# A change to a kernel

A Trainium2 kernel in raw Bass. Each change is traced through the code before it is run; then its result is given, and at the end why.

## The inputs

From the reference program:

~~~python
D_MODEL = 1024
BATCH = 1
SEQ = 512
DEPTH = 2
MEM_LEN = 256
D_FF = 2816
CONV_CH = 256
CONV_W = 31
SC_CH = 256
SC_W = 3
N_HEADS = 8
HEAD_DIM = 64
ATT_W = N_HEADS * HEAD_DIM
IDX_HEADS = 4
IDX_DIM = 64
TOPK_MAX = 256
Q_BLOCK = 128
ROPE_THETA = 10000.0
XA_HEADS = 4
XA_DIM = D_MODEL // XA_HEADS
MIX_W = CONV_CH + SC_CH + ATT_W
SPLIT_SIZES = (CONV_CH, CONV_CH,
               SC_CH, SC_CH, SC_CH,
               ATT_W, ATT_W, ATT_W,
               IDX_HEADS * IDX_DIM, IDX_DIM, IDX_HEADS)
N_IN = sum(SPLIT_SIZES)
SPLIT_POINTS = tuple(int(v) for v in np.cumsum(SPLIT_SIZES)[:-1])
IDX_SCALE = (IDX_HEADS ** -0.5) * (IDX_DIM ** -0.5)
EPS = 1e-6
MLA_HEADS = 4
MLA_NOPE = 128
MLA_ROPE = 64
MLA_V = 128
MLA_Q_RANK = 384
MLA_KV_RANK = 256
MLA_ROPE_BASE = 10000.0
GLA_HEADS = 4
GLA_DK = 32
GLA_DV = 64
GLA_GATE_RANK = 16
GLA_GATE_NORM = 16.0
GLA_CHUNK = 64
RET_HEADS = 4
RET_DK = 32
RET_DV = 64
RET_CHUNK = 64
RET_ROPE_BASE = 10000.0
D_IN = sum(IN_SIZES)
def setup_inputs(seed=0):
    out = dict(first_inputs(seed))
    for name, value in second_inputs(seed + 1).items():
        if name != "x":
            out[name + "_2"] = value
    return out
def setup_inputs(seed=0):
    import zlib
    import numpy as np
    out = dict(_drawn_inputs(seed))
    spreads = {}
    factors = {'ffn1_norm': 3.982,
     'conf_ln_g': 4.667,
     'conf_ln_b': 3.669,
     'xa_norm': 8.0,
     'mem_norm': 8.0,
     'ffn2_norm': 3.561,
     'final_norm': 3.674,
     'mla_q_norm_2': 6.896,
     'mla_out_norm_2': 9.217,
     'gla_b_gate_2': 8.0,
     'gla_out_norm_2': 21.883,
     'ret_out_norm_2': 33.301,
     'ffn_norm_2': 3.228,
     'ffn_conv_b_2': 4.66,
     'final_norm_2': 21.581}
    for name, (base, spread) in spreads.items():
        noise = np.random.default_rng([zlib.crc32(name.encode()), seed]).standard_normal(out[name].shape)
        drawn = base * np.exp(spread * noise) if base else spread * noise
        out[name] = __import__('jax').numpy.asarray(drawn.astype(out[name].dtype))
    for name, factor in factors.items():
        out[name] = (out[name] * factor).astype(out[name].dtype)
    return out
~~~

## The kernel

This version passes the check below. Parts that the changes do not touch are left out, as marked.

~~~python
import numpy as np
import concourse.bass as bass
from concourse import mybir
F32 = mybir.dt.float32
F32R = mybir.dt.float32r
I32 = mybir.dt.int32
U8 = mybir.dt.uint8
ACT = mybir.ActivationFunctionType
ALU = mybir.AluOpType
AXX = mybir.AxisListType.X
P = 128
S = 512
T = S // P
D = 1024
KD = D // P
L = 2
F = 2816
KF = F // P
M = 256
MT = M // P
A = KD * P
KH = KF // 2
DN = KH * P
HEADS = 8
IDXH = 4
TOPK = 128
CONVW = 31
# ... lines 28 to 43 left out
LEAD = 2
# ... lines 45 to 53 left out
        self.sem, self.per_layer, self.lead = sem, per_layer, lead
# ... lines 55 to 59 left out
        self.half = layer * (per_layer // 2) + i + (stack_start + c) // 2
        self.slot = c % 2
def program(nc, x_in, mem_in, pos_in, par1, par2, convpar, consts, masks, gate_w,
            gu1, dn1, widx, mid, gu2, dn2, mix2, up2, dn3, y_out):
    leads = []
    def sig(name, per_layer, lead=0):
        s = Signal(nc.alloc_semaphore(name), per_layer, lead)
        if lead:
            leads.append((s.sem, lead))
        return s
    start = (nc.sbuf_base + 63) // 64 * 64
    arena = nc.alloc_sbuf_tensor("arena", [P, (nc.sbuf_usable_end - start) // 4 - 32], F32)
    top = [start]
    def place(name, shape, dt=F32, at=None):
        where = top[0] if at is None else at
        t = nc.alloc_sbuf_tensor_at(name, [P] + list(shape), dt, offset=where)
        if at is None:
            top[0] += (int(np.prod(shape)) * (1 if dt == U8 else 4) + 31) // 32 * 32
            assert top[0] <= nc.sbuf_usable_end, (name, top[0], nc.sbuf_usable_end)
        return t
    x = place("x", [KD, S])
    hh_at = top[0]
    hh = place("h_hi", [KD, S], F32R)
    yf_at = top[0]
    hl = place("h_lo", [KD, S], F32R)
    yf = place("branch_out", [KD, S], at=yf_at)
    raw = place("w_raw", [2, DN])
    wh = place("w_hi", [2, DN], F32R)
    wl = place("w_lo", [2, DN], F32R)
# ... lines 89 to 91 left out
    ident = place("ident", [P])
    causal = place("causal", [S])
    cols = place("cols", [4])
    p1 = place("params1", [NPAR1])
    p2 = place("params2", [NPAR2])
    st = place("stats", [3, 48])
    sq_at = top[0]
    sq = place("squares", [2, S])
# ... lines 100 to 105 stand in the diff
    small = place("small", [4, 4])
    cpar = place("conv_par", [KF, 4])
    rt = dg[:, :, :, :].rearrange("p b e c -> p (b e c)")[:, 0:3 * S].rearrange("p (n s) -> p n s", n=3)
    region = top[0]
    ah = place("act_hi", [KF, S], F32R)
    al = place("act_lo", [KF, S], F32R)
    after_act = top[0]
    top[0] = keep1 = (nc.sbuf_usable_end - 64 - 4 * (2 * S + KD * M)) // 32 * 32
# ... lines 114 to 117 left out
    top[0] = region
# ... lines 119 to 122 left out
    qk_swap = place("qk_swap", [KD, S], at=qk_hi_at)
    qk_raw = place("qk_raw", [KD, S], at=qk_lo_at)
# ... lines 125 to 129 left out
    ix_swap = place("ix_swap", [3, S], at=v_at)
    ix_raw = place("ix_raw", [3, S], at=v_at + 3 * S * 4)
    bias = place("bias", [1280])
    best = place("best", [8])
    widx_tok = place("w_idx", [16])
# ... lines 135 to 147 stand in the diff
    pt_lo = [place(f"probsT_lo{e}", [T, S], F32R) for e in range(2)]
    assert top[0] <= keep1
    top[0] = region
    mh_hi = place("mem_hi", [KD, M], F32R)
    mh_lo = place("mem_lo", [KD, M], F32R)
    mf = place("mem_scaled", [2, M])
    km_hi = place("kmem_hi", [KD, M], F32R)
    km_lo = place("kmem_lo", [KD, M], F32R)
# ... lines 156 to 164 left out
    top[0] = region
# ... lines 166 to 191 left out
    top[0] = ret_at_byte
# ... lines 193 to 196 left out
    top[0] = max(top[0], ret_end)
# ... lines 198 to 208 left out
    top[0] = branch_at
# ... lines 210 to 222 left out
    bank = [banks[:, i, :] for i in range(8)]
    class Ring:
        raw_in = [nc.alloc_semaphore("ring_raw_in0"), nc.alloc_semaphore("ring_raw_in1")]
        hi = nc.alloc_semaphore("ring_hi")
        split = nc.alloc_semaphore("ring_split")
        done = nc.alloc_semaphore("ring_done")
# ... lines 229 to 239 left out
    class NormSems:
        sq = sig("norm_squared", 0)
        sum = sig("norm_summed", 0, LEAD)
# ... lines 243 to 248 left out
        lo = sig("norm_lo", 0, LEAD)
# ... lines 250 to 261 left out
    memnorm = Norm(KD, 0, 0, 0, tiles=MT)
    N1, N2 = 4 * KD, 2 * KD + 3 + 2
    ffn1norm, mixnorm, xanorm, ffn2norm = [Norm(KD, 1 + i, KD * (1 + i), KD * i, 4, N1) for i in range(4)]
    finalnorm = Norm(KD, 1 + 4 * L, KD + N1 * L, 0)
    attnorm, cqnorm, cknorm, ffn3norm = [
        Norm(k, 2 + 4 * L + i, 2 * KD + N1 * L + before, N1 * L + before, 4, N2)
        for i, (k, before) in enumerate([(KD, 0), (3, KD), (2, KD + 3), (KD, KD + 5)])]
    endnorm = Norm(KD, 2 + 8 * L, 2 * KD + (N1 + N2) * L, 0)
    class FfnSems:
        conv = sig("ffn_conv", 0)
# ... lines 272 to 284 left out
    class AttentionSems:
        score = sig("att_score", 0)
# ... lines 287 to 310 left out
    ffn1, ffn2, ffn3 = Ffn("ffn1", ffn1norm, 0, 2), Ffn("ffn2", ffn2norm, 1, 2), Ffn("ffn3", ffn3norm, 2 * L, 1)
# ... lines 312 to 318 stand in the diff
    logit, relu, score = sig("logit_ps", 12), sig("relu", 12, LEAD), sig("idx_score", 12, LEAD)
# ... lines 320 to 324 left out
    glu, conv1 = sig("glu", 3), sig("conv1", 2 * CONVW)
# ... lines 326 to 357 left out
    def par1_at(group, k):
        return p1[:, group * KD + k:group * KD + k + 1]
    CW0 = 5 * KD
    CB0, LG0, LB0, SC0 = CW0 + 2 * CONVW, CW0 + 2 * CONVW + 2, CW0 + 2 * CONVW + 4, CW0 + 2 * CONVW + 6
    FIN1 = SC0 + 6
    QN0, KN0, MO0, GB0, GO0, RO0, FN0 = KD, KD + 3, KD + 5, KD + 9, KD + 10, KD + 12, KD + 14
# ... lines 364 to 366 left out
    def mm3(pe, out, w_hi, w_lo, m_hi, m_lo, start, stop):
        pe.matmul(out, w_hi, m_hi, start=start, stop=False, skip_group_check=True)
        pe.matmul(out, w_hi, m_lo, start=False, stop=False, skip_group_check=True)
        return pe.matmul(out, w_lo, m_hi, start=False, stop=stop, skip_group_check=True)
# ... lines 371 to 384 left out
        def at(c, i=0):
# ... lines 386 to 401 left out
        def at(c, i=0):
# ... lines 403 to 412 left out
    def swap_halves(act, dst, src, half, sem):
        for b in range(0, P, 2 * half):
            act.dma_start(dst[b:b + half], src[b + half:b + 2 * half]).then_inc(sem, 16)
            act.dma_start(dst[b + half:b + 2 * half], src[b:b + half]).then_inc(sem, 16)
    def norm_act_squares(act, n, l, src, ready, width=S):
        for k in range(n.k):
            ready(act, k)
            act.wait_ge(n.sum.sem, n.sum(l, max(k - 1, 0)))
            act.activation(sq[:, k % 2, 0:width], src(k), ACT.Square).then_inc(n.sq.sem, 1)
# ... lines 422 to 424 left out
    def norm_act_hi(act, n, l, hi_dst, width=S):
# ... lines 426 to 440 stand in the diff
            .then_inc(n.inv.sem, 1)
        v.wait_ge(n.inv.sem, n.inv(l, 1))
        v.reciprocal(st[:, 1, 0:n.tiles], st[:, 0, 0:n.tiles]).then_inc(n.inv.sem, 1)
    def refine_root(v, root, square, tmp, sem, done):
        v.tensor_tensor(tmp, root, root, ALU.mult).then_inc(sem, 1)
        v.wait_ge(sem, done + 1)
        v.scalar_tensor_tensor(tmp, tmp, -0.5, square, ALU.mult, ALU.mult).then_inc(sem, 1)
        v.wait_ge(sem, done + 2)
        v.scalar_tensor_tensor(root, tmp, 1.5, root, ALU.add, ALU.mult).then_inc(sem, 1)
        v.wait_ge(sem, done + 3)
# ... lines 451 to 456 left out
    def norm_dve_scale(v, n, l, src, gain, hi_dst, lo_dst, plain_dst=None, width=S):
        v.wait_ge(n.spread.sem, n.spread(l, 2))
        def lo(k):
            v.wait_ge(n.hi.sem, n.hi(l, k + 1))
            v.tensor_tensor(lo_dst(k), hf[:, k % 2, 0:width], f32(hi_dst(k)), ALU.subtract).then_inc(n.lo.sem, 1)
        for k in range(n.k):
            if plain_dst is None:
                v.wait_ge(n.lo.sem, n.lo(l, max(k - 1, 0)))
            out = hf[:, k % 2, 0:width] if plain_dst is None else plain_dst(k)
            if gain is None:
                v.tensor_tensor(out, src(k), bank[7][:, 0:width], ALU.mult).then_inc(n.scaled.sem, 1)
# ... lines 468 to 474 left out
    def norm_pe_totals(pe, n, l):
        pe.wait_ge(n.sum.sem, n.sum(l, n.k))
# ... lines 477 to 484 left out
    def norm_act(act, n, l, src, ready, hi_dst=None, width=S):
        norm_act_squares(act, n, l, src, ready, width)
        norm_act_root(act, n, l)
# ... lines 488 to 494 stand in the diff
    def norm_pe(pe, n, l):
# ... lines 496 to 499 left out
    def hh_tile(k):
        return hh[:, k, :]
    def hl_tile(k):
        return hl[:, k, :]
    def column_tile(pe, ch, out, k_tiles, m_hi, m_lo, first=0, ready=None):
# ... lines 505 to 511 left out
    def landed(pe, ch):
        pe.wait_ge(Ring.split, ch.n + 1 + LEAD)
    def products_done(eng, ch):
        eng.wait_ge(Ring.done, ch.n + 1 + LEAD)
    def ffn_pe(pe, f, l, at):
# ... lines 517 to 526 left out
        with pe.Fori(0, KD // 2) as i:
            for s in range(2):
                pe.wait_ge(f.x.sem, f.x(l, i * 2 + (s - 1)))
                for half in range(2):
                    ch = at(2 * KF + half, i * 2 + s)
                    landed(pe, ch)
                    pe.wait_ge(f.act_lo.sem, f.act_lo(l, KH * (half + 1)))
# ... lines 534 to 537 left out
                    mm.then_inc(Ring.done, 1)
    def ffn_act(act, f, l, at, ready, conv):
        norm_act(act, f.norm, l, x_tile, ready, hh_tile)
        with act.Fori(0, KF // 2) as i:
            for s in range(2):
                tile = i * 2 + s
                if conv:
                    products_done(act, at(0, tile))
                    act.wait_ge(f.act.sem, f.act(l, i * 2 + (s - 1)))
                    act.activation(cv[:, s, 0:S], bank[s][:, :], ACT.Identity, bias=cpar[:, bass.ds(tile, 1), 3],
                                   scale=cpar[:, bass.ds(tile, 1), 2]).then_inc(f.conv.sem, 1)
                    act.wait_ge(f.conv.sem, f.conv(l, tile * 3 + 3))
                    act.activation(sg[:, s, :], cv[:, s, 0:S], ACT.Silu).then_inc(f.silu.sem, 1)
                else:
                    products_done(act, at(0, tile))
                    act.wait_ge(f.act.sem, f.act(l, i * 2 + (s - 1)))
# ... lines 554 to 560 stand in the diff
                tile = i * 2 + s
                if conv:
                    for lag in (1, 2):
                        v.wait_ge(f.conv.sem, f.conv(l, tile * 3 + lag))
                        v.scalar_tensor_tensor(cv[:, s, lag:S], bank[s][:, 0:S - lag],
                                               cpar[:, bass.ds(tile, 1), 2 - lag], cv[:, s, lag:S],
                                               ALU.mult, ALU.add).then_inc(f.conv.sem, 1)
                products_done(v, at(1, tile))
                v.wait_ge(f.silu.sem, f.silu(l, tile + 1))
                v.wait_ge(f.act_hi.sem, f.act_hi(l, i * 2 + (s - 1)))
                v.tensor_tensor(af[:, s, :], sg[:, s, :], bank[2 + s][:, :], ALU.mult).then_inc(f.act.sem, 1)
# ... lines 572 to 581 stand in the diff
            if s < a.items:
                pe.wait_ge(freed.sem, freed(l, s - NB + 1))
                emit_score(s // T, s % T, bank[score_banks[s % NB]]).then_inc(a.score.sem, 1)
# ... lines 585 to 621 left out
    def attention_dve(v, a, l, scale, score_banks, bias_of, key_tiles, t_hi, t_lo, emit_y):
        for s in range(a.items + AHEAD + LAG + 3):
# ... lines 624 to 653 left out
            if emit_y is not None and s >= T + AHEAD + LAG + 2 and (s - AHEAD - LAG - 2) % T == 0:
# ... lines 655 to 658 left out
        return lambda c, i=0: Chunk(0, C1, l, c, i)
    def mid_chunk(l, m):
# ... lines 661 to 666 stand in the diff
        return slice(64 * (h % 2), 64 * (h % 2) + 64)
# ... lines 668 to 671 left out
    def kv_parts(i):
        if i < 8:
            return km_hi[:, i, :], km_lo[:, i, :], M
        half, mt = (i - 8) // 2, (i - 8) % 2
# ... lines 676 to 678 left out
    def mix1_pe(pe, l):
        norm_pe(pe, mixnorm, l)
        def tile(j, ready=None):
            ch = mid_chunk(l, tile_chunk(j))
            landed(pe, ch)
            pe.wait_ge(evicted.sem, evicted(l, j - 1))
# ... lines 685 to 699 stand in the diff
            r, q = head_rows(h), slice(t * P, (t + 1) * P)
            n = (t + 1) * P
            pe.wait_ge(rope1.sem, rope1(l, 15))
# ... lines 703 to 710 stand in the diff
            landed(pe, ch)
            for kk in range(2):
                for t in range(T):
                    rows = slice(t * P, (t + 1) * P)
                    mm = mm3(pe, bank[4 + t][:, :], hh[:, 2 * c + kk, rows], hl[:, 2 * c + kk, rows],
# ... lines 716 to 722 stand in the diff
        for k in range(2):
            mm = pe.matmul(bank[2][:, :], ones[:, :], acc[:, k, :], start=(k == 0), stop=(k == 1))
        mm.then_inc(ln_mean.sem, 1)
        for k in range(2):
            pe.wait_ge(ln_sq.sem, ln_sq(l, k + 1))
            mm = pe.matmul(bank[3][:, :], ones[:, :], sq[:, k, :], start=(k == 0), stop=(k == 1))
        mm.then_inc(ln_var.sem, 1)
        pe.wait_ge(rope1.sem, rope1(l, 55))
        pe.wait_ge(evicted.sem, evicted(l, 21))
# ... lines 732 to 753 left out
    def xat_pe(pe, l):
# ... lines 755 to 767 left out
        for half in range(2):
            if half == 1:
                pe.wait_ge(kv_lo.sem, kv_lo(l, 8))
            for c in range(4):
                ch = mid_chunk(l, MEMV_CHUNK + 4 * half + c)
                landed(pe, ch)
                for kk in range(2):
                    for mt in range(MT):
                        rows = slice(mt * P, (mt + 1) * P)
# ... lines 777 to 780 left out
        for d in range(KD):
# ... lines 782 to 784 left out
            column_tile(pe, ch, bank[d % 2][:, :], KD, hh_tile, hl_tile,
                        ready=lambda k: pe.wait_ge(xanorm.lo.sem, xanorm.lo(l, k + 1))).then_inc(Ring.done, 1)
# ... lines 787 to 803 left out
        for d in range(KD):
# ... lines 805 to 807 left out
            column_tile(pe, ch, bank[d % 2][:, :], KD, hh_tile, hl_tile).then_inc(Ring.done, 1)
# ... lines 809 to 842 stand in the diff
            act.activation(hh[:, 2 + k, :], yb[:, k, :], ACT.Copy).then_inc(yab_hi.sem, 1)
        for k in range(2):
            act.wait_ge(ln_dev.sem, ln_dev(l, k + 1))
            act.activation(sq[:, k, :], acc[:, k, :], ACT.Square).then_inc(ln_sq.sem, 1)
        act.wait_ge(ln_inv.sem, ln_inv(l, 2))
        act.activation(aval[:, 0, :], asig[:, 1, :], ACT.Sqrt).then_inc(ln_rstd.sem, 1)
        act.wait_ge(par1_in.sem, par1_in(l, 16))
        for k in range(2):
            act.wait_ge(ln_y.sem, ln_y(l, k + 1))
            act.activation(acc[:, k, :], acc[:, k, :], ACT.Silu, bias=p1[:, LB0 + k:LB0 + k + 1],
                           scale=p1[:, LG0 + k:LG0 + k + 1]).then_inc(ya.sem, 1)
            act.wait_ge(ya.sem, ya(l, k + 1))
            act.activation(hh[:, k, :], acc[:, k, :], ACT.Copy).then_inc(yab_hi.sem, 1)
        act.wait_ge(yab_lo.sem, yab_lo(l, 4))
        def out_hi(h):
            r = head_rows(h)
            act.activation(hh[r, 4 + h // 2, :], bank[4 + h % 2][r, :], ACT.Copy).then_inc(dsa.y_hi.sem, 1)
        attention_act(act, dsa, l, 64 ** -0.5, None, causal_tiles, pt_hi, out_hi)
    def xat_act(act, l):
        for k in range(KD):
            act.wait_ge(mscaled.sem, mscaled(l, k + 1))
            act.activation(mh_hi[:, k, :], mf[:, k % 2, :], ACT.Copy).then_inc(mhi.sem, 1)
        norm_act_squares(act, xanorm, l, x_tile, lambda a, k: a.wait_ge(out1_x.sem, out1_x(l, k + 1)))
# ... lines 866 to 877 left out
        for d in range(KD):
            products_done(act, mid_chunk(l, XQ_CHUNK + d))
            act.activation(qx_hi[:, d, :], bank[d % 2][:, :], ACT.Copy).then_inc(qx_hi_s.sem, 1)
# ... lines 881 to 885 left out
    def rotate(v, raw_tile, swapped, cos, sin, tmp, hi, lo, sem, n, ready):
        v.tensor_tensor(tmp[:, 0, :], raw_tile, cos, ALU.mult).then_inc(sem, 1)
        ready()
        v.tensor_tensor(tmp[:, 1, :], swapped, sin, ALU.mult).then_inc(sem, 1)
        v.wait_ge(sem, n + 2)
        v.tensor_tensor(tmp[:, 2, :], tmp[:, 0, :], tmp[:, 1, :], ALU.add).then_inc(sem, 1)
# ... lines 892 to 894 left out
        return v.tensor_tensor(lo, tmp[:, 2, :], f32(hi), ALU.subtract)
    def mix1_dve(v, l):
        norm_dve(v, mixnorm, l, x_tile, lambda k: par1_at(1, k), hh_tile, hl_tile)
        v.wait_ge(tab_sin, 2)
        def rope(j):
            hi = ix_hi[:, j, :] if j < 3 else qk_hi[:, j - 3, :]
# ... lines 901 to 910 stand in the diff
            t, h = 1 + i // IDXH, i % IDXH
            n = (t + 1) * P
            w = widx_tok[:, 4 * t + h:4 * t + h + 1]
            v.wait_ge(relu.sem, relu(l, i + 1))
            if h == 0:
                v.tensor_scalar(dsa_bias(t), rbuf[:, i % 2, 0:n], w, None, ALU.mult).then_inc(score.sem, 1)
            else:
                v.wait_ge(score.sem, score(l, i))
                v.scalar_tensor_tensor(dsa_bias(t), rbuf[:, i % 2, 0:n], w, dsa_bias(t), ALU.mult, ALU.add)\
                    .then_inc(score.sem, 1)
        v.wait_ge(score.sem, score(l, 12))
        for t in range(1, T):
            diag = bias[:, BIAS_AT[t] + t * P:BIAS_AT[t] + (t + 1) * P]
            v.tensor_tensor(diag, diag, causal[:, 3 * P:S], ALU.add).then_inc(cut.sem, 1)
# ... lines 925 to 935 left out
        v.tensor_scalar(dsa_bias(0), causal[:, 3 * P:S], 1.0, None, ALU.mult).then_inc(bias_s.sem, 1)
        v.wait_ge(topk.sem, topk(l, 3 * 2 * ROUNDS))
# ... lines 938 to 964 stand in the diff
        v.wait_ge(scin.sem, scin(l, 2))
        for lag in range(3):
            for k in range(2):
                w = p1[:, SC0 + 2 * (2 - lag) + k:SC0 + 2 * (2 - lag) + k + 1]
                if lag == 0:
                    v.tensor_scalar(yb[:, k, :], cgate[:, k, :], w, None, ALU.mult).then_inc(scconv.sem, 1)
                else:
                    v.wait_ge(scconv.sem, scconv(l, 2 * lag + k - 1))
                    v.scalar_tensor_tensor(yb[:, k, lag:S], cgate[:, k, 0:S - lag], w, yb[:, k, lag:S],
                                           ALU.mult, ALU.add).then_inc(scconv.sem, 1)
        v.wait_ge(scconv.sem, scconv(l, 6))
        for k in range(2):
            v.tensor_tensor(yb[:, k, :], yb[:, k, :], bgate[:, k, :], ALU.mult).then_inc(yb_s.sem, 1)
        for k in range(2):
            v.wait_ge(yab_hi.sem, yab_hi(l, k + 1))
            v.wait_ge(yb_s.sem, yb_s(l, k + 1))
            v.tensor_tensor(hl[:, 2 + k, :], yb[:, k, :], f32(hh[:, 2 + k, :]), ALU.subtract).then_inc(yab_lo.sem, 1)
        v.wait_ge(ln_mean.sem, ln_mean(l, 1))
        v.wait_ge(conv1.sem, conv1(l, 2 * CONVW))
# ... lines 984 to 989 left out
        v.reciprocal(asig[:, 1, :], asig[:, 0, :]).then_inc(ln_inv.sem, 1)
        v.wait_ge(ln_rstd.sem, ln_rstd(l, 1))
        refine_root(v, aval[:, 0, :], asig[:, 0, :], asig[:, 1, :], ln_inv.sem, ln_inv(l, 2))
        for k in range(2):
            v.tensor_tensor(acc[:, k, :], acc[:, k, :], aval[:, 0, :], ALU.mult).then_inc(ln_y.sem, 1)
        for k in range(2):
            v.wait_ge(yab_hi.sem, yab_hi(l, 3 + k))
            v.tensor_tensor(hl[:, k, :], acc[:, k, :], f32(hh[:, k, :]), ALU.subtract).then_inc(yab_lo.sem, 1)
# ... lines 998 to 1005 left out
    def xat_dve(v, l):
# ... lines 1007 to 1009 left out
        for k in range(KD):
            v.wait_ge(mlo.sem, mlo(l, max(k - 1, 0)))
            v.tensor_scalar(mf[:, k % 2, :], memn[:, k, :], par1_at(3, k), None, ALU.mult).then_inc(mscaled.sem, 1)
# ... lines 1013 to 1022 stand in the diff
            v.tensor_tensor(lo, kv_bank(i)[:, 0:n], f32(hi), ALU.subtract).then_inc(kv_lo.sem, 1)
        for i in range(4):
            kv(i)
        norm_dve_inverse(v, xanorm, l)
        norm_dve_diagonals(v, xanorm, l)
        for i in range(4, 8):
            kv(i)
        norm_dve_scale(v, xanorm, l, x_tile, lambda k: par1_at(2, k), hh_tile, hl_tile)
# ... lines 1031 to 1036 left out
        def out_lo(h):
            for e in range(2):
                v.wait_ge(xat.y_hi.sem, xat.y_hi(l, 2 * h + e + 1))
# ... lines 1040 to 1048 stand in the diff
        return j if j < 11 else j + 4
    VZ_CHUNK, U_CHUNK, OUT2_CHUNK = 11, 19, 24
# ... lines 1051 to 1069 left out
    def mix2_pe(pe, l):
        norm_pe(pe, attnorm, l)
        def tile(j):
            ch = mix2_chunk(l, z_chunk(j))
            landed(pe, ch)
            pe.wait_ge(z_ev.sem, z_ev(l, j - 1))
            column_tile(pe, ch, bank[j % 2][:, :], KD, hh_tile, hl_tile,
                        ready=lambda k: pe.wait_ge(attnorm.lo.sem, attnorm.lo(l, k + 1))).then_inc(Ring.done, 1)
# ... lines 1078 to 1084 left out
        for c in range(4):
            ch = mix2_chunk(l, VZ_CHUNK + c)
            landed(pe, ch)
            for kk in range(2):
                for t in range(T):
                    rows = slice(t * P, (t + 1) * P)
# ... lines 1091 to 1121 left out
        for lv in range(LEVELS):
            pe.wait_ge(lev_q.sem, lev_q(l, 2 * (lv + 1)))
            for a in range(T):
                n = lv * T + a
                pe.wait_ge(lev_at.sem, lev_at(l, n - 1))
                rows = slice(a * P, (a + 1) * P)
# ... lines 1128 to 1150 left out
        ch = mix2_chunk(l, U_CHUNK + 3)
# ... lines 1152 to 1156 left out
        ch = mix2_chunk(l, U_CHUNK + 4)
        landed(pe, ch)
        pe.wait_ge(u_lo.sem, u_lo(l, 6))
        for t in range(T):
            rows = slice(t * P, (t + 1) * P)
# ... lines 1162 to 1180 left out
        for k in range(KD):
            pe.wait_ge(hs_sq.sem, hs_sq(l, k + 1))
            for t in range(T):
                rows = slice(t * P, (t + 1) * P)
# ... lines 1185 to 1209 left out
    def mix2_act(act, l):
        norm_act(act, attnorm, l, x_tile, lambda a, k: a.wait_ge(ffn3.x.sem, ffn3.x(l, k + 1 - KD)), hh_tile)
        def evict(j):
            products_done(act, mix2_chunk(l, z_chunk(j)))
            dst = (glr[:, :], gqk[:, 0, :], gqk[:, 1, :], rqk[:, 0, :], rqk[:, 1, :], kr_raw[:, :], cq[:, 0, :],
                   cq[:, 1, :], cq[:, 2, :], ckv[:, 0, :], ckv[:, 1, :], gates[:, 0, :], gates[:, 1, :],
                   gates[:, 2, :], gates[:, 3, :])[j]
            act.activation(dst, bank[j % 2][:, :], ACT.Silu if j >= 11 else ACT.Copy).then_inc(z_ev.sem, 1)
# ... lines 1218 to 1267 left out
        for i in range(14):
            products_done(act, u_chunk(l, i))
            dst = qr_raw[:, i - 4, :] if i in (4, 5) else u_parts(i)[0]
# ... lines 1271 to 1291 left out
    def mix2_dve(v, l):
# ... lines 1293 to 1295 left out
        v.tensor_scalar(zb[:, 0, :], bank[7][:, :], p2[:, GB0:GB0 + 1], None, ALU.add).then_inc(gk_dve.sem, 1)
# ... lines 1297 to 1300 left out
        for e in range(2):
# ... lines 1302 to 1307 left out
            v.tensor_tensor(rqk[:, e, :], rt[:, 0, :], rt[:, 1, :], ALU.add).then_inc(rrope.sem, 1)
# ... lines 1309 to 1313 left out
        v.scalar_tensor_tensor(zb[:, 0, :], zb[:, 0, :], 0.0, zb[:, 1, :], ALU.min, ALU.subtract)\
# ... lines 1315 to 1322 stand in the diff
            v.wait_ge(ret_ps.sem, ret_ps(l, b + 1))
# ... lines 1324 to 1381 left out
        for i in range(14):
            hi, lo = u_parts(i)
# ... lines 1384 to 1409 left out
        for k in range(KD):
            if k + 1 < KD:
                diagonals(k + 1)
            gain = p2[:, out_gain(k):out_gain(k) + 1]
            v.wait_ge(hs_bc.sem, hs_bc(l, k + 1))
            v.wait_ge(hs_hi.sem, hs_hi(l, k - 1))
            v.scalar_tensor_tensor(hf[:, k % 2, :], yf[:, k, :], gain, bank[2 + k % 2][:, :], ALU.mult, ALU.mult)\
                .then_inc(hs_n.sem, 1)
            v.wait_ge(hs_n.sem, hs_n(l, k + 1))
            if k >= 4:
                v.tensor_tensor(hf[:, k % 2, :], hf[:, k % 2, :], gates[:, k - 4, :], ALU.mult).then_inc(hs_g.sem, 1)
# ... lines 1421 to 1429 stand in the diff
        return lambda c, i=0: Chunk(0, C1, l, 61 + MIX1_CHUNKS + c, i)
    def ffn3_at(l):
        return lambda c, i=0: Chunk(L * C1, C2, l, MIX2_CHUNKS + c, i)
    CONST_LOADS = 7
    with nc.Block() as block:
        @block.sync
        def _(sp):
            sp.dma_start(x[:, :, :], x_in).then_inc(x_in_sem, 16)
            sp.dma_start(memn[:, :, :], mem_in).then_inc(x_in_sem, 16)
            for dst, c0, c1 in ((ident[:, :], *CONST["ident"]), (causal[:, :], *CONST["causal"]),
                                (halfcol[:, :], *CONST["halfcol"]), (cols[:, :], *CONST["cols"])):
                sp.dma_start(dst, consts[:, c0:c1]).then_inc(consts_in, 16)
# ... lines 1442 to 1446 left out
            with sp.Fori(0, L) as l:
                sp.wait_ge(ffn1.norm.hi.sem, ffn1.norm.hi(l, 0))
                sp.dma_start(p1[:, :], par1[l, :, :]).then_inc(par1_in.sem, 16)
# ... lines 1450 to 1479 left out
        def _(act):
# ... lines 1481 to 1483 left out
            for e in range(2):
                act.wait_ge(tab, 17)
                act.activation((cos1, sin1)[e][:, :], rt[:, 2, :] if e == 0 else rbuf[:, 0, :], ACT.Sin)\
                    .then_inc(tab_sin, 1)
            with act.Fori(0, L) as l:
                ffn_act(act, ffn1, l, ffn1_at(l), lambda a, k: a.wait_ge(ffn2.x.sem, ffn2.x(l, k + 1 - KD)), False)
                mix1_act(act, l)
                xat_act(act, l)
                ffn_act(act, ffn2, l, ffn2_at(l), lambda a, k: a.wait_ge(wo_x.sem, wo_x(l, k + 1)), False)
# ... lines 1493 to 1500 stand in the diff
        def _(v):
            v.memset(ones[:, :], 1.0).then_inc(setup, 1)
# ... lines 1503 to 1508 stand in the diff
                steps[0] += 1
                ins.then_inc(tab, 1)
                v.wait_ge(tab, steps[0])
            pos, ang, turns = rt[:, 0, :], rt[:, 2, :], rbuf[:, 0, :]
            step(v.tensor_copy(pos, rt[:, 1, :].bitcast(I32)))
            step(v.tensor_scalar(ang, pos, cols[:, 0:1], None, ALU.mult))
            step(v.tensor_scalar(turns, ang, 1.0 / (2 * PI), ROUND, ALU.mult, ALU.add))
            step(v.tensor_scalar(turns, turns, -ROUND, None, ALU.add))
            for part in TWO_PI_PARTS:
                step(v.scalar_tensor_tensor(ang, turns, -part, ang, ALU.mult, ALU.add))
            over = rbuf[:, 1, :]
# ... lines 1520 to 1522 left out
            step(v.tensor_scalar(ang, ang, PI / 2, None, ALU.add))
            step(v.tensor_tensor(ang, ang, over, ALU.add))
# ... lines 1525 to 1543 stand in the diff
            pe.wait_ge(led, len(leads))
            pe.wait_ge(setup, 2)
            pe.wait_ge(consts_in, 16 * CONST_LOADS)
            norm_pe(pe, memnorm, 0)
            with pe.Fori(0, L) as l:
                ffn_pe(pe, ffn1, l, ffn1_at(l))
# ... lines 1550 to 1596 left out
def layouts(inputs):
    a = {k: np.asarray(v) for k, v in inputs.items()}
    def rows(m):
        return m.reshape(-1, P, m.shape[-1]).transpose(1, 0, 2)
    def col_chunks(w):
        k, n = w.shape[0] // P, w.shape[1] // P
        return w.reshape(k, P, n, P).transpose(2, 1, 0, 3).reshape(n, P, k * P)
    def value_chunks(w):
        k = w.shape[0] // P
        return w.reshape(k // 2, 2, P, S).transpose(0, 2, 1, 3).reshape(k // 2, P, 2 * S)
    def gate_up(g, u):
        return np.concatenate([np.stack([col_chunks(g[l]), col_chunks(u[l])], axis=1).reshape(2 * KF, P, A)
                               for l in range(L)])
    def down(w):
        return np.concatenate([col_chunks(w[l]).reshape(KD, P, 2, DN).transpose(0, 2, 1, 3).reshape(2 * KD, P, DN)
                               for l in range(L)])
    def pieces(w, sizes):
        return np.split(w, np.cumsum(sizes)[:-1], axis=1)
    def columns(*vectors):
        return np.concatenate([v.reshape(-1, P).T for v in vectors], axis=1)
    mid, widx, par1 = [], [], []
    for l in range(L):
# ... lines 1619 to 1626 stand in the diff
        par1.append(columns(a["ffn1_norm"][l], a["mix_norm"][l], a["xa_norm"][l], a["mem_norm"][l], a["ffn2_norm"][l],
                            a["conf_dw"][l].reshape(-1), a["conf_dw_b"][l], a["conf_ln_g"][l], a["conf_ln_b"][l],
# ... lines 1629 to 1672 left out
~~~

## The check

Each version is built for the chip and then run in the instruction-level simulator with its race detector on. The run must end, and the outputs must be finite and agree with the reference within bounds. A version can fail by a data race, a semaphore race, a deadlock, NaN or inf, wrong values, a read of memory that it has not written, or a refusal by the build. The simulator fills memory that was never written with NaN and refuses most reads of bytes that still belong to an earlier tile. The race detector takes semaphore waits and drains, with what follows from them, as order. Queue order serves between TensorE's matmuls and transposes, except in the row-tile case below; on another engine it does not order a compute instruction's write after an earlier compute instruction's read, whatever the distance. It also counts as data races, when nothing orders them, two engines on one PSUM bank and 32-partition quadrant, reads included; two matmuls from different row tiles of one tiling mode into one bank and quadrant; and two Pool instructions in which different Q7 cores both read or both write the same 16 partitions, the cores being counted from each operand's start partition. A wait on an engine's compute instruction covers its earlier compute instructions. Most reads of SBUF or PSUM bytes last written under another tensor's name are refused, padding included.

## Change 1, to the kernel above

~~~diff
--- before.py
+++ after.py
@@ -100,6 +100,7 @@
     hf = place("scaled", [2, S])
     probs = place("probs", [4, S], at=sq_at)
     ssum = place("square_sum", [S])
+    widx_row = ssum
     dg = place("diagonals", [2, 8, P])
     one = place("one", [4])
     gate_cells = place("gate_cells", [7])
@@ -135,13 +136,14 @@
     conv_at = top[0]
     aval = place("a_val", [2, S])
     asig = place("a_sig", [2, S])
+    bgate_at = top[0]
     bgate = place("b_gate", [2, S])
     bh = place("b_h", [2, S])
     cgate = place("c_gate", [2, S])
-    rbuf = place("relu", [2, S], at=top[0])
     xpad = place("conv_in", [2, CONVW - 1 + S])
     acc = place("conv_acc", [2, S])
     yb = bh
+    rbuf = place("relu", [2, S], at=bgate_at)
     assert top[0] <= keep1 and after_act <= keep1
     top[0] = conv_at
     pt_hi = [place(f"probsT_hi{e}", [T, S], F32R) for e in range(2)]
@@ -312,7 +314,7 @@
     H1, O1 = HEADS + XH, HEADS + 2 * XH
     dsa, xat = Attention(HEADS, 1, (0, 0), (H1, O1)), Attention(XH, 2, (HEADS, HEADS), (H1, O1))
     mla = Attention(MH, 1, (H1 * L, O1 * L), (MH, MH))
-    widx_tok_s = sig("widx_tok", 1)
+    widx_row_s, widx_ps, widx_tok_s = sig("widx_row", 1), sig("widx_ps", 1), sig("widx_tok", 1)
     evicted = sig("proj_evicted", 21, LEAD)
     swap1 = [sig(f"swap1_{j}", 64) for j in range(11)]
     rope1 = sig("rope1", 11 * 5)
@@ -426,15 +428,23 @@
         for k in range(n.k):
             act.wait_ge(n.scaled.sem, n.scaled(l, k + 1))
             act.activation(hi_dst(k), hf[:, k % 2, 0:width], ACT.Copy).then_inc(n.hi.sem, 1)
+    def norm_dve_sum_tile(v, n, l, k, width=S):
+        v.wait_ge(n.sq.sem, n.sq(l, k + 1))
+        if k == 0:
+            v.tensor_scalar(ssum[:, 0:width], sq[:, 0, 0:width], 1.0, None, ALU.mult).then_inc(n.sum.sem, 1)
+        else:
+            v.wait_ge(n.sum.sem, n.sum(l, k))
+            v.tensor_tensor(ssum[:, 0:width], ssum[:, 0:width], sq[:, k % 2, 0:width], ALU.add)\
+                .then_inc(n.sum.sem, 1)
     def norm_dve_sum(v, n, l, width=S):
         for k in range(n.k):
-            v.wait_ge(n.sq.sem, n.sq(l, k + 1))
-            if k == 0:
-                v.tensor_scalar(ssum[:, 0:width], sq[:, 0, 0:width], 1.0, None, ALU.mult).then_inc(n.sum.sem, 1)
-            else:
-                v.wait_ge(n.sum.sem, n.sum(l, k))
-                v.tensor_tensor(ssum[:, 0:width], ssum[:, 0:width], sq[:, k % 2, 0:width], ALU.add)\
-                    .then_inc(n.sum.sem, 1)
+            norm_dve_sum_tile(v, n, l, k, width)
+    def add_tiles(v, add, n, l):
+        for d in range(KD):
+            add(d)
+            if d >= 1:
+                norm_dve_sum_tile(v, n, l, d - 1)
+        norm_dve_sum_tile(v, n, l, KD - 1)
     def norm_dve_inverse(v, n, l):
         v.wait_ge(n.spread.sem, n.spread(l, 1))
         v.tensor_scalar(st[:, 0, 0:n.tiles], bank[6][:, 0:n.tiles], 1.0 / (n.k * P), 1e-6, ALU.mult, ALU.add)\
@@ -488,7 +498,6 @@
         if hi_dst is not None:
             norm_act_hi(act, n, l, hi_dst, width)
     def norm_dve(v, n, l, src, gain, hi_dst=None, lo_dst=None, plain_dst=None, width=S):
-        norm_dve_sum(v, n, l, width)
         norm_dve_inverse(v, n, l)
         norm_dve_diagonals(v, n, l)
         norm_dve_scale(v, n, l, src, gain, hi_dst, lo_dst, plain_dst, width)
@@ -554,7 +563,7 @@
                     act.activation(sg[:, s, :], bank[s][:, :], ACT.Silu).then_inc(f.silu.sem, 1)
                 act.wait_ge(f.act.sem, f.act(l, tile + 1))
                 act.activation(ah[:, bass.ds(tile, 1), :], af[:, s, :], ACT.Copy).then_inc(f.act_hi.sem, 1)
-    def ffn_dve(v, f, l, at, gain, conv, half):
+    def ffn_dve(v, f, l, at, gain, conv, half, next_norm, next_l):
         norm_dve(v, f.norm, l, x_tile, gain, hh_tile, hl_tile)
         with v.Fori(0, KF // 2) as i:
             for s in range(2):
@@ -572,10 +581,11 @@
                 v.wait_ge(f.act_hi.sem, f.act_hi(l, tile + 1))
                 v.tensor_tensor(al[:, bass.ds(tile, 1), :], af[:, s, :], f32(ah[:, bass.ds(tile, 1), :]),
                                 ALU.subtract).then_inc(f.act_lo.sem, 1)
-        for d in range(KD):
+        def add(d):
             products_done(v, at(2 * KF + 1, d))
             v.scalar_tensor_tensor(x[:, d, :], bank[4 + d % 2][:, :], half, x[:, d, :], ALU.mult, ALU.add)\
                 .then_inc(f.x.sem, 1)
+        add_tiles(v, add, next_norm, next_l)
     def attention_pe(pe, a, l, emit_score, score_banks, freed, key_tiles, emit_out, emptied):
         NB = len(score_banks)
         for s in range(a.items + AHEAD + LAG + 1):
@@ -661,6 +671,7 @@
         return Chunk(0, C1, l, 61 + m)
     def tile_chunk(j):
         return j if j < 15 else j + 4
+    CONV_TILE, IDX_TILE, SHORT_TILE = 0, 4, 15
     V_CHUNK, OUT_CHUNK, MEMK_CHUNK, MEMV_CHUNK, XQ_CHUNK, XO_CHUNK = 15, 25, 33, 41, 49, 57
     IDX_SCALE = IDXH ** -0.5 * 64 ** -0.5
     def head_rows(h):
@@ -685,15 +696,19 @@
             column_tile(pe, ch, bank[j % 2][:, :], KD, hh_tile, hl_tile).then_inc(Ring.done, 1)
         ch = at1(l)(60)
         landed(pe, ch)
+        for k in range(KD):
+            pe.wait_ge(mixnorm.lo.sem, mixnorm.lo(l, k + 1))
+            mm = mm3(pe, bank[4][0:IDXH, :], wh[:, ch.slot, 4 * k:4 * k + 4], wl[:, ch.slot, 4 * k:4 * k + 4],
+                     hh[:, k, :], hl[:, k, :], k == 0, k == KD - 1)
+        mm.then_inc(Ring.done, 1)
+        for j in range(2):
+            tile(j)
+        pe.wait_ge(widx_row_s.sem, widx_row_s(l, 1))
         for t in range(T):
-            for k in range(KD):
-                if t == 0:
-                    pe.wait_ge(mixnorm.lo.sem, mixnorm.lo(l, k + 1))
-                rows = slice(t * P, (t + 1) * P)
-                mm = mm3(pe, bank[4][:, 4 * t:4 * t + 4], hh[:, k, rows], hl[:, k, rows],
-                         wh[:, ch.slot, 4 * k:4 * k + 4], wl[:, ch.slot, 4 * k:4 * k + 4], k == 0, k == KD - 1)
-        mm.then_inc(Ring.done, 1)
-        for j in range(7):
+            mm = pe.matmul(bank[5][:, 4 * t:4 * t + 4], widx_row[0:IDXH, t * P:(t + 1) * P], ident[0:IDXH, 0:IDXH],
+                           start=True, stop=True)
+        mm.then_inc(widx_ps.sem, 1)
+        for j in range(2, SHORT_TILE):
             tile(j)
         for i in range(12):
             t, h = 1 + i // IDXH, i % IDXH
@@ -703,8 +718,6 @@
             pe.wait_ge(relu.sem, relu(l, i - 1))
             mm3(pe, bank[2 + i % 2][:, 0:n], ix_hi[r, h // 2, q], ix_lo[r, h // 2, q], ix_hi[r, 2, 0:n],
                 ix_lo[r, 2, 0:n], True, True).then_inc(logit.sem, 1)
-        for j in range(7, 15):
-            tile(j)
         pe.wait_ge(widx_tok_s.sem, widx_tok_s(l, 1))
         for c in range(4):
             ch = mid_chunk(l, V_CHUNK + c)
@@ -716,7 +729,7 @@
                              wh[:, ch.slot, kk * S:(kk + 1) * S], wl[:, ch.slot, kk * S:(kk + 1) * S],
                              c == 0 and kk == 0, c == 3 and kk == 1)
             mm.then_inc(Ring.done, 1)
-        for j in range(15, 21):
+        for j in range(SHORT_TILE, 21):
             tile(j)
         pe.wait_ge(conv1.sem, conv1(l, 2 * CONVW))
         pe.wait_ge(score.sem, score(l, 12))
@@ -809,34 +822,39 @@
     def mix1_act(act, l):
         norm_act(act, mixnorm, l, x_tile, lambda a, k: a.wait_ge(ffn1.x.sem, ffn1.x(l, k + 1)), hh_tile)
         products_done(act, at1(l)(60))
-        act.activation(widx_tok[:, :], bank[4][:, 0:16], ACT.Copy, scale=IDX_SCALE).then_inc(widx_tok_s.sem, 1)
+        act.activation(widx_row[0:IDXH, :], bank[4][0:IDXH, :], ACT.Copy, scale=IDX_SCALE).then_inc(widx_row_s.sem, 1)
         def evict(j):
             products_done(act, mid_chunk(l, tile_chunk(j)))
-            if j < 3:
-                dst = ix_raw[:, j, :]
-            elif j < 11:
-                dst = qk_raw[:, j - 3, :]
+            rotary = j - IDX_TILE if IDX_TILE <= j < SHORT_TILE else None
+            if rotary is None:
+                n = j if j < IDX_TILE else j - SHORT_TILE + 4
+                dst = (aval, asig, cgate, bh, bgate)[n // 2][:, n % 2, :]
+            elif rotary < 3:
+                dst = ix_raw[:, rotary, :]
             else:
-                dst = (aval, asig, cgate, bh, bgate)[(j - 11) // 2][:, (j - 11) % 2, :]
-            func = ACT.Sigmoid if j in (13, 14) else ACT.Copy
+                dst = qk_raw[:, rotary - 3, :]
+            func = ACT.Sigmoid if j in (2, 3) else ACT.Copy
             act.activation(dst, bank[j % 2][:, :], func).then_inc(evicted.sem, 1)
-            if j < 11:
+            if rotary is not None:
                 act.wait_ge(evicted.sem, evicted(l, j + 1))
-                swapped = ix_swap[:, j, :] if j < 3 else qk_swap[:, j - 3, :]
-                swap_halves(act, swapped, dst, 32, swap1[j].sem)
-        for j in range(7):
+                swapped = ix_swap[:, rotary, :] if rotary < 3 else qk_swap[:, rotary - 3, :]
+                swap_halves(act, swapped, dst, 32, swap1[rotary].sem)
+        for j in range(3):
+            evict(j)
+        act.wait_ge(widx_ps.sem, widx_ps(l, 1))
+        act.activation(widx_tok[:, :], bank[5][:, 0:16], ACT.Copy).then_inc(widx_tok_s.sem, 1)
+        for j in range(3, SHORT_TILE):
             evict(j)
         for i in range(12):
             n = (2 + i // IDXH) * P
             act.wait_ge(logit.sem, logit(l, i + 1))
             act.wait_ge(score.sem, score(l, i - 1))
             act.activation(rbuf[:, i % 2, 0:n], bank[2 + i % 2][:, 0:n], ACT.Relu).then_inc(relu.sem, 1)
-        for j in range(7, 15):
-            evict(j)
         products_done(act, mid_chunk(l, V_CHUNK + 3))
         for t in range(T):
             act.activation(v_hi[:, t, :], bank[4 + t][:, :], ACT.Copy).then_inc(v_hi_s.sem, 1)
-        for j in range(15, 21):
+        act.wait_ge(score.sem, score(l, 12))
+        for j in range(SHORT_TILE, 21):
             evict(j)
         for k in range(2):
             act.wait_ge(yb_s.sem, yb_s(l, k + 1))
@@ -901,10 +919,25 @@
             lo = ix_lo[:, j, :] if j < 3 else qk_lo[:, j - 3, :]
             raw_tile = ix_raw[:, j, :] if j < 3 else qk_raw[:, j - 3, :]
             swapped = ix_swap[:, j, :] if j < 3 else qk_swap[:, j - 3, :]
-            v.wait_ge(evicted.sem, evicted(l, j + 1))
+            v.wait_ge(evicted.sem, evicted(l, IDX_TILE + j + 1))
             rotate(v, raw_tile, swapped, cos1[:, :], sin1[:, :], rt, hi, lo, rope1.sem,
                    rope1(l, 5 * j), lambda: v.wait_ge(swap1[j].sem, swap1[j](l, 64))).then_inc(rope1.sem, 1)
-        for j in range(3):
+        v.memset(xpad[:, :, 0:CONVW - 1], 0.0).then_inc(glu.sem, 1)
+        v.wait_ge(evicted.sem, evicted(l, 4))
+        for k in range(2):
+            v.tensor_tensor(xpad[:, k, CONVW - 1:], aval[:, k, :], asig[:, k, :], ALU.mult).then_inc(glu.sem, 1)
+        v.wait_ge(glu.sem, glu(l, 3))
+        for j in range(CONVW):
+            for k in range(2):
+                w = p1[:, CW0 + 2 * j + k:CW0 + 2 * j + k + 1]
+                if j == 0:
+                    v.tensor_scalar(acc[:, k, :], xpad[:, k, 0:S], w, p1[:, CB0 + k:CB0 + k + 1], ALU.mult, ALU.add)\
+                        .then_inc(conv1.sem, 1)
+                else:
+                    v.wait_ge(conv1.sem, conv1(l, 2 * j + k - 1))
+                    v.scalar_tensor_tensor(acc[:, k, :], xpad[:, k, j:j + S], w, acc[:, k, :], ALU.mult, ALU.add)\
+                        .then_inc(conv1.sem, 1)
+        for j in range(7):
             rope(j)
         v.wait_ge(widx_tok_s.sem, widx_tok_s(l, 1))
         for i in range(12):
@@ -938,27 +971,12 @@
         for t in range(1, T):
             v.tensor_scalar(dsa_bias(t), dsa_bias(t), TAKEN_BELOW, MASKED, ALU.is_gt, ALU.mult)\
                 .then_inc(bias_s.sem, 1)
-        for j in range(3, 11):
+        for j in range(7, 11):
             rope(j)
         for t in range(T):
             v.wait_ge(v_hi_s.sem, v_hi_s(l, t + 1))
             v.tensor_tensor(v_lo[:, t, :], bank[4 + t][:, :], f32(v_hi[:, t, :]), ALU.subtract)\
                 .then_inc(v_lo_s.sem, 1)
-        v.memset(xpad[:, :, 0:CONVW - 1], 0.0).then_inc(glu.sem, 1)
-        v.wait_ge(evicted.sem, evicted(l, 15))
-        for k in range(2):
-            v.tensor_tensor(xpad[:, k, CONVW - 1:], aval[:, k, :], asig[:, k, :], ALU.mult).then_inc(glu.sem, 1)
-        v.wait_ge(glu.sem, glu(l, 3))
-        for j in range(CONVW):
-            for k in range(2):
-                w = p1[:, CW0 + 2 * j + k:CW0 + 2 * j + k + 1]
-                if j == 0:
-                    v.tensor_scalar(acc[:, k, :], xpad[:, k, 0:S], w, p1[:, CB0 + k:CB0 + k + 1], ALU.mult, ALU.add)\
-                        .then_inc(conv1.sem, 1)
-                else:
-                    v.wait_ge(conv1.sem, conv1(l, 2 * j + k - 1))
-                    v.scalar_tensor_tensor(acc[:, k, :], xpad[:, k, j:j + S], w, acc[:, k, :], ALU.mult, ALU.add)\
-                        .then_inc(conv1.sem, 1)
         v.wait_ge(evicted.sem, evicted(l, 21))
         for k in range(2):
             v.tensor_tensor(cgate[:, k, :], cgate[:, k, :], bh[:, k, :], ALU.mult).then_inc(scin.sem, 1)
@@ -1013,10 +1031,10 @@
             if k >= 1:
                 mem_lo(k - 1)
         mem_lo(KD - 1)
-        for d in range(KD):
+        def add_mix(d):
             products_done(v, mid_chunk(l, OUT_CHUNK + d))
             v.tensor_tensor(x[:, d, :], x[:, d, :], bank[d % 2][:, :], ALU.add).then_inc(out1_x.sem, 1)
-        norm_dve_sum(v, xanorm, l)
+        add_tiles(v, add_mix, xanorm, l)
         def kv(i):
             hi, lo, n = kv_parts(i)
             v.wait_ge(kv_hi.sem, kv_hi(l, i + 1))
@@ -1040,9 +1058,10 @@
                 v.tensor_tensor(hl[:, 2 * h + e, :], bank[4 + 2 * (h % 2) + e][:, :], f32(hh[:, 2 * h + e, :]),
                                 ALU.subtract).then_inc(xat.y_lo.sem, 1)
         attention_dve(v, xat, l, 256 ** -0.5, XSCORE_BANKS, None, lambda t: MT, xpt_hi, xpt_lo, out_lo)
-        for d in range(KD):
+        def add_cross(d):
             products_done(v, mid_chunk(l, XO_CHUNK + d))
             v.tensor_tensor(x[:, d, :], x[:, d, :], bank[d % 2][:, :], ALU.add).then_inc(wo_x.sem, 1)
+        add_tiles(v, add_cross, ffn2norm, l)
     def mix2_chunk(l, m):
         return Chunk(L * C1, C2, l, m)
     def z_chunk(j):
@@ -1315,8 +1334,10 @@
             .then_inc(gk_dve.sem, 1)
         v.wait_ge(gk_dve.sem, gk_dve(l, 3))
         v.tensor_tensor_scan(cum[:, :], scanmask[:, :], zb[:, 0, :], 0.0, ALU.mult, ALU.add).then_inc(gk_dve.sem, 1)
+        norm_dve_sum(v, cqnorm, l)
         norm_dve(v, cqnorm, l, lambda k: cq[:, k, :], lambda k: p2[:, QN0 + k:QN0 + k + 1],
                  lambda k: cq_hi[:, k, :], lambda k: cq_lo[:, k, :])
+        norm_dve_sum(v, cknorm, l)
         norm_dve(v, cknorm, l, lambda k: ckv[:, k, :], lambda k: p2[:, KN0 + k:KN0 + k + 1],
                  lambda k: ck_hi[:, k, :], lambda k: ck_lo[:, k, :])
         for b, (a, c) in enumerate(BLOCKS):
@@ -1421,9 +1442,10 @@
                 v.wait_ge(hs_g.sem, hs_g(l, k - 3))
             v.wait_ge(hs_hi.sem, hs_hi(l, k + 1))
             v.tensor_tensor(hl[:, k, :], hf[:, k % 2, :], f32(hh[:, k, :]), ALU.subtract).then_inc(hs_lo.sem, 1)
-        for d in range(KD):
+        def add_mix(d):
             products_done(v, mix2_chunk(l, OUT2_CHUNK + d))
             v.tensor_tensor(x[:, d, :], x[:, d, :], bank[d % 2][:, :], ALU.add).then_inc(out2_x.sem, 1)
+        add_tiles(v, add_mix, ffn3norm, l)
     def ffn1_at(l):
         return lambda c, i=0: Chunk(0, C1, l, c, i)
     def ffn2_at(l):
@@ -1493,8 +1515,8 @@
             norm_act(act, finalnorm, 0, x_tile, lambda a, k: a.wait_ge(ffn2.x.sem, ffn2.x(L - 1, k + 1)))
             act.wait_ge(finalnorm.scaled.sem, finalnorm.scaled(0, KD))
             with act.Fori(0, L) as l:
+                mix2_act(act, l)
                 act.wait_ge(cpar_in.sem, cpar_in(l, 16))
-                mix2_act(act, l)
                 ffn_act(act, ffn3, l, ffn3_at(l), lambda a, k: a.wait_ge(out2_x.sem, out2_x(l, k + 1)), True)
             norm_act(act, endnorm, 0, x_tile, lambda a, k: a.wait_ge(ffn3.x.sem, ffn3.x(L - 1, k + 1)))
         @block.vector
@@ -1503,6 +1525,7 @@
             v.wait_ge(led, len(leads))
             v.wait_ge(consts_in, 16 * CONST_LOADS)
             v.wait_ge(x_in_sem, 32)
+            norm_dve_sum(v, memnorm, 0, M)
             norm_dve(v, memnorm, 0, lambda k: memn[:, k, :], None, plain_dst=lambda k: memn[:, k, :], width=M)
             steps = [0]
             def step(ins):
@@ -1525,19 +1548,21 @@
             step(v.tensor_scalar(ang, ang, PI, -PI, ALU.min, ALU.max))
             while steps[0] < 17:
                 step(v.memset(over[:, 0:1], 0.0))
+            norm_dve_sum(v, ffn1norm, 0)
             with v.Fori(0, L) as l:
                 v.wait_ge(par1_in.sem, par1_in(l, 16))
-                ffn_dve(v, ffn1, l, ffn1_at(l), lambda k: par1_at(0, k), False, 0.5)
+                ffn_dve(v, ffn1, l, ffn1_at(l), lambda k: par1_at(0, k), False, 0.5, mixnorm, l)
                 mix1_dve(v, l)
                 xat_dve(v, l)
-                ffn_dve(v, ffn2, l, ffn2_at(l), lambda k: par1_at(4, k), False, 0.5)
+                ffn_dve(v, ffn2, l, ffn2_at(l), lambda k: par1_at(4, k), False, 0.5, ffn1norm, l + 1)
             norm_dve(v, finalnorm, 0, x_tile, lambda k: p1[:, FIN1 + k:FIN1 + k + 1], plain_dst=x_tile)
             v.wait_ge(finalnorm.scaled.sem, finalnorm.scaled(0, KD))
+            norm_dve_sum(v, attnorm, 0)
             with v.Fori(0, L) as l:
                 v.wait_ge(par2_in.sem, par2_in(l, 16))
                 v.wait_ge(cpar_in.sem, cpar_in(l, 16))
                 mix2_dve(v, l)
-                ffn_dve(v, ffn3, l, ffn3_at(l), lambda k: p2[:, FN0 + k:FN0 + k + 1], True, 1.0)
+                ffn_dve(v, ffn3, l, ffn3_at(l), lambda k: p2[:, FN0 + k:FN0 + k + 1], True, 1.0, attnorm, l + 1)
             norm_dve(v, endnorm, 0, x_tile, lambda k: p2[:, FIN2 + k:FIN2 + k + 1], plain_dst=x_tile)
         @block.tensor
         def _(pe):
@@ -1619,8 +1644,8 @@
         a_val, a_gate, b_gate, c_gate, b_h, q, k, v, q_idx, k_idx, w_idx = pieces(
             a["w_in"][l], (256, 256, 256, 256, 256, 512, 512, 512, 256, 64, IDXH))
         mem_k, mem_v = a["xa_wkv"][l][:, :D], a["xa_wkv"][l][:, D:]
-        mid += [col_chunks(q_idx), col_chunks(np.concatenate([k_idx, k_idx], axis=1)), col_chunks(k), col_chunks(q),
-                col_chunks(a_val), col_chunks(a_gate), value_chunks(v), col_chunks(c_gate), col_chunks(b_h),
+        mid += [col_chunks(a_val), col_chunks(a_gate), col_chunks(q_idx), col_chunks(np.concatenate([k_idx, k_idx], axis=1)),
+                col_chunks(k), col_chunks(q), value_chunks(v), col_chunks(c_gate), col_chunks(b_h),
                 col_chunks(b_gate), col_chunks(a["w_out"][l]), col_chunks(mem_k), value_chunks(mem_v[:, :S]),
                 value_chunks(mem_v[:, S:]), col_chunks(a["xa_wq"][l]), col_chunks(a["xa_wo"][l])]
         widx.append(rows(w_idx).reshape(P, 4 * KD))
~~~

### Trace

1. Hunks in order.
   - `widx_row = ssum`: a second Python name for one [P, 512] F32 tensor.
   - `rbuf` moves from `top[0]` (over `xpad`) to `bgate_at` (over `bgate`).
   - New signals `widx_row_s` and `widx_ps`, one per layer.
   - `norm_dve_sum` is split into per-tile sums. `add_tiles` interleaves residual adds with the next norm's sums, and `norm_dve` loses its own sum.
   - `ffn_dve` takes `next_norm, next_l`.
   - `mix1_pe`: index weights are computed as rows in bank 4 [0:4], then turned through bank 5. Tiles 0..14 all come before the logits.
   - `mix1_act`: evict destinations are renumbered, and there is a `score(l, 12)` wait before tile 15.
   - `mix1_dve`: GLU and convolution move first, followed by ropes 0..6.
   - xat, mix2 and setup: sums are placed explicitly, and ACT's `cpar_in` wait moves after `mix2_act`.
   - `layouts`: `a_val` and `a_gate` go to the front of `mid`.

2. Does the new chunk order match? `mid` gives a_val 0-1, a_gate 2-3, q_idx 4-5, k_idx 6, k 7-10, q 11-14, v 15-18, c_gate 19-20, b_h 21-22, b_gate 23-24. `tile_chunk` maps 0..14 to themselves and 15..20 to 19..24. In `evict`, j=0,1 go to aval and j=2,3 to asig with Sigmoid. j=4..6 go to ix_raw 0..2, and j=7..14 to qk_raw 0..7. j=15 gives n=4, which is cgate[0]; j=17 gives bh[0]; j=20 gives n=9, which is bgate[1]. `rope(j)` waits for `IDX_TILE + j + 1`: rope 0 needs 5 evictions and rope 10 needs 15. All agree.

3. Index weights. The stationary operand is `wh[:, slot, 4k:4k+4]`, the moving one `hh[:, k, :]` of 512 columns, and the output is bank 4 on partitions 0..3, which is one full bank row. The contraction is over 128 partitions, giving w.T @ h as [4, 512]. The turn uses lhsT [4, 128] and ident[0:4, 0:4], giving [128, 4] at columns 4t. That matches `widx_tok[:, 4*t + h]`. Both turn operands are F32 and start at partition 0.
   Does `start=True` at t=1 harm columns 0..3? The Trainium skill's PSUM page says `first_mm` clears bits, not data, so finished columns stay readable. No group accumulates later.

4. Banks 4 and 5 were last read by DVE in the FFN adds. PE waits for `mixnorm.lo(l, k + 1)` before writing bank 4, and that increment comes from DVE after those adds and their completion is covered. Bank 5 is written later on PE. ACT reads bank 4 after `products_done(at1(l)(60))`, and bank 5 after `widx_ps`. The V matmuls into banks 4..7 wait for `widx_tok_s`, an ACT increment later than both reads. Bank 7's broadcast is finished once lo reaches 8.

5. Is `ssum` safe to hold the row? Its earlier reader is the mixnorm totals matmul, which comes before the product of chunk 60 on PE, and ACT waits for that product. PE reads after `widx_row_s`. The next writer is DVE in xanorm's k=0 sum; DVE has by then waited for `widx_tok_s`, which follows `widx_ps` and so PE's reads. The same tensor object is used, so the name rule is met.

6. Handshake trip: PE does widx, tile 0, tile 1, then waits for `widx_row_s`, which ACT posts before evict 0. PE does four turns, then tile 2 (needs 1 eviction). ACT evicts 0, 1, 2 and waits for `widx_ps`, already issued ahead of tile 2. PE's tile 3 needs 2 evictions and tile 4 needs 3, all given before ACT's wait. No cycle.

7. `rbuf` over `bgate`, each [2, 512]. ACT's Relu writes wait for `score(l, i - 1)`, so slot i%2 has been consumed. DVE's last read is score op 12, and ACT waits for `score(l, 12)` before evict 15, hence before evicts 19 and 20 write bgate. Could the wait hang? DVE's score ops need only relu, which ACT issued earlier, and widx_tok. DVE reaches them after the convolution (evicted 4) and ropes 0..6 (evicted 11); ACT's evicts to 14 have no DVE wait. Closed. In setup `rbuf` is written before it is read under its own name.

8. Early convolution. `xpad`, `aval` and `asig` lie over the FFN's activations. DVE's `products_done(v, at(2 * KF + 1, d))` covers PE's reads. DVE also waited for every `act_hi`. ACT's first evict follows PE's tile 0, which follows mixnorm, so al's DVE writes and PE's reads are past. Old `rbuf` overlapped `xpad`; the move removes that overlap. `acc` is filled early and nothing printed writes it until LN. The convolution's waits: at j=1, k=0, `conv1(l, 1)`; at j=30, k=1, `conv1(l, 60)`; each names the previous write of the same `acc[:, k]`. `p1` is covered by DVE's `par1_in` at loop top.

9. `v_hi` overlaps ix_swap/ix_raw. ACT writes it after the relus, whose logits waited for `rope1(l, 15)`, and those ropes waited for the swap DMAs. So reads by DMA and DVE are past. Logits use banks 2 and 3; LN reuses them after `score(l, 12)`.

10. Sums in `add_tiles`: add 0, add 1, sum 0, add 2, sum 1, ..., add 7, sum 6, sum 7. Sum 0 needs sq 1, and ACT's square 0 needs x count 1. Square 2 needs `sum(l, 1)`, sum 0. At the end sum 7 needs square 7, which needs sum count 6 and x count 8. PE's product d needs x count d-1, reached before sum d-2 is even required. No cycle, provided ACT reaches the squares without needing DVE past this point.

11. Does ACT reach them? After ffn1 it runs `norm_act(mixnorm)`. In xat it runs the mhi loop, then xanorm squares; DVE's `mem_lo(KD - 1)` precedes its adds, so mhi is fed. After xat come ffn2norm squares. After ffn2 comes the next trip's ffn1norm. After mix2 comes `cpar_in`, then ffn3norm: DVE already waits for the same `cpar_in(l, 16)` at its own loop top, so that load does not depend on this point. After ffn3, the next trip begins with `mix2_act` and attnorm squares, no longer behind the next layer's `cpar_in`; the move removes a possible stall. `cpar` is read by ACT in ffn3 only in the printed lines, after the wait.

12. Last trips: DVE sums for `ffn1norm` at l+1 = L = 2 while ACT squares for `finalnorm`. ffn1norm has index 1 and tile base KD with strides 4 and N1; at L that is 1 + 4L and KD + N1*L, equal to finalnorm's. attnorm at L gives 2 + 8L and 2*KD + (N1+N2)*L, since N2 = 8+3+2+8 = 21: endnorm's. The third base differs for finalnorm (0), but sq and sum are the counts shared with memnorm's KD tiles, so the second base serves them. The body of Norm is left out; the constructor numbers agree.

13. Is every norm summed exactly once? memnorm, ffn1norm(0), attnorm(0), cqnorm and cknorm are explicit. mixnorm is in ffn1, xanorm in out, ffn2norm in cross, ffn1norm(1) and final in ffn2, ffn3norm in mix2, attnorm(1) and end in ffn3. Yes. The first sum before the layer loop also waits for ACT's squares after the Sin calls, so `dg` is not overwritten while `rt` is being read. `norm_dve_sum(attnorm, 0)` follows finalnorm's scaled wait, as ACT's squares do.

14. `ssum` rewritten at k=0: each earlier totals read on PE was followed by a DVE wait on `spread`. `sq` slot k%2 is rewritten only after `sum(l, k - 1)`. Consecutive sums wait for `sum(l, k)`. Consecutive ropes are guarded by the rope1 counts, as `rotate` waits for `n + 2` before rewriting tmp 2.

15. Weighing: no fault found. The riskiest new access is bgate's eviction over `rbuf`, closed by `act.wait_ge(score.sem, score(l, 12))`. Next is the shared final count, closed by the arithmetic of step 12. What remains is in unseen parts (SP's load waits, Norm's body). The forecast is a pass.

Verdict before the run: it passes the check (chance of passing: 85 in 100).

### Result

The version passed the check.

## Why change 1 passed

A near version deadlocked:

~~~text
DeadlockException: Deadlock detected!
simulate(): machine quiescent with 8 timeline(s) still parked — deadlock:
  Core 0: PE waits for DVE, DVE waits for ACT, ACT waits for SP, SP waits for PL, PL waits for PE.
  The program has branches, so an instruction said to be still to come may never run.
  Core 0: PE is stuck at I-13157 (FusedRegOps, just before kernel.py:370): ffn3_x (Sem144) is 10 and must be >= 11. DVE I-6771 (TensorScalarPtr, kernel.py:586) adds 1 on each pass of its loop, and DVE is stuck in that loop at I-6781; 7 more instructions would add to it.
[cut]
~~~

From that version to this one:

~~~diff
--- before.py
+++ after.py
@@ -1516,6 +1516,6 @@
             act.wait_ge(finalnorm.scaled.sem, finalnorm.scaled(0, KD))
             with act.Fori(0, L) as l:
+                mix2_act(act, l)
                 act.wait_ge(cpar_in.sem, cpar_in(l, 16))
-                mix2_act(act, l)
                 ffn_act(act, ffn3, l, ffn3_at(l), lambda a, k: a.wait_ge(out2_x.sem, out2_x(l, k + 1)), True)
             norm_act(act, endnorm, 0, x_tile, lambda a, k: a.wait_ge(ffn3.x.sem, ffn3.x(L - 1, k + 1)))
~~~

The riskiest spot is the DVE add loop of ffn3, where sums for the next layer's norm now stand between the residual adds. `ffn_dve(v, ffn3, ..., attnorm, l + 1)` runs add 0, add 1, then sum 0, and sum 0 waits for `n.sq(l + 1, 1)`, a square that ACT issues at the start of `mix2_act(act, l + 1)`. By the code, ACT must therefore reach those squares while DVE is still in layer l.

The near version put `act.wait_ge(cpar_in.sem, cpar_in(l, 16))` ahead of `mix2_act`. Its message shows the cycle: PE waits for DVE, DVE for ACT, ACT for SP, SP for PL, PL for PE. `ffn3_x` stood at 10 where 11 was needed. That fits a starting lead of 8 (likely; the definition is left out) plus two adds, with DVE held at sum 0. PE's wait `f.x(l, i * 2 + (s - 1))` then asks for a third add at i = 2, s = 0. Why SP's load of the next `cpar` waits for Pool is in left-out lines.

Here `mix2_act(act, l)` comes first, so the squares are issued before that load is needed, and `cpar` is first read by ACT in `ffn_act`, after the wait. The rule is in the code: no wait before the squares may depend on adds that lie behind their sums.

The trace in hindsight. Step 11 decided it: it followed ACT to the squares after ffn3 and saw `mix2_act` "no longer behind the next layer's `cpar_in`". The near version shows that what step 11 called "a possible stall" was a deadlock in that run. Step 15 ranked the `bgate` eviction as riskiest and did not mention this order. Step 12 rested on the left-out body of Norm, step 9 on left-out placements around `v_at`, and step 14's rope claim on left-out lines of `rotate`. The pass settles the shared final counts, the `rbuf` overlay and the handshake over `widx_row` for the simulator only; the chip was not run.

To carry over. When next-norm sums are interleaved with residual adds across a layer loop, check every wait on the squaring engine before those squares, including the next trip's first wait, for a load that depends on the remaining adds.
